# A change to a kernel

A Trainium2 kernel in raw Bass. Each change is traced through the code before it is run; then its result is given, and at the end why.

## The inputs

From the reference program:

~~~python
D_MODEL = 2048
BATCH = 1
SEQ = 256
DEPTH = 2
N_A = DEPTH // 2
N_B = DEPTH - N_A
POOL_WINDOWS = (2, 4, 8, 16)
N_POOL_GROUPS = len(POOL_WINDOWS)
POOL_GROUP = D_MODEL // N_POOL_GROUPS
N_HEADS = 16
QK_NOPE_DIM = 128
QK_ROPE_DIM = 64
QK_DIM = QK_NOPE_DIM + QK_ROPE_DIM
V_DIM = 128
Q_LORA_RANK = 512
KV_LORA_RANK = 512
ROPE_BASE = 10000.0
ATTN_SCALE = 1.0 / math.sqrt(QK_DIM)
Q_BLOCK = 128
FFN_MULT = 256
D_FF = ((8 * D_MODEL + 3 * FFN_MULT - 1) // (3 * FFN_MULT)) * FFN_MULT
NORM_EPS = 1e-6
POS_OFFSET_MAX = 4096
kernel_name = "yoco_pool_mla_hybrid"
_drawn_inputs = setup_inputs
def setup_inputs(seed: int = 0) -> dict:
    key = jax.random.key(seed)
    ks = jax.random.split(key, 24)
    f32 = jnp.float32
    def dense(k, shape, fan_in):
        return jax.random.normal(k, shape, f32) * (fan_in ** -0.5)
    def gain(k, shape):
        return 1.0 + 0.05 * jax.random.normal(k, shape, f32)
    x = jax.random.normal(ks[0], (BATCH, SEQ, D_MODEL), f32)
    positions = (jax.random.randint(ks[1], (BATCH, 1), 0, POS_OFFSET_MAX, dtype=jnp.int32)
                 + jnp.arange(SEQ, dtype=jnp.int32)[None, :])
    return {
        "x": x,
        "positions": positions,
        "pool_norm": gain(ks[2], (N_A, D_MODEL)),
        "pool_w": dense(ks[3], (N_A, N_POOL_GROUPS, POOL_GROUP, POOL_GROUP), POOL_GROUP),
        "pool_scale": gain(ks[4], (N_A, D_MODEL)),
        "kv_in_norm": gain(ks[5], (D_MODEL,)),
        "w_kv_a": dense(ks[6], (D_MODEL, KV_LORA_RANK + QK_ROPE_DIM), D_MODEL),
        "kv_latent_norm": gain(ks[7], (KV_LORA_RANK,)),
        "w_kv_b": dense(ks[8], (KV_LORA_RANK, N_HEADS * (QK_NOPE_DIM + V_DIM)), KV_LORA_RANK),
        "attn_norm": gain(ks[9], (N_B, D_MODEL)),
        "w_q_a": dense(ks[10], (N_B, D_MODEL, Q_LORA_RANK), D_MODEL),
        "q_latent_norm": gain(ks[11], (N_B, Q_LORA_RANK)),
        "w_q_b": dense(ks[12], (N_B, Q_LORA_RANK, N_HEADS * QK_DIM), Q_LORA_RANK),
        "w_o": dense(ks[13], (N_B, N_HEADS * V_DIM, D_MODEL), N_HEADS * V_DIM),
        "ffn_norm": gain(ks[14], (DEPTH, D_MODEL)),
        "w_gate": dense(ks[15], (DEPTH, D_MODEL, D_FF), D_MODEL),
        "w_up": dense(ks[16], (DEPTH, D_MODEL, D_FF), D_MODEL),
        "w_down": dense(ks[17], (DEPTH, D_FF, D_MODEL), D_FF),
        "final_norm": gain(ks[18], (D_MODEL,)),
    }
def setup_inputs(seed=0):
    import zlib
    import numpy as np
    out = dict(_drawn_inputs(seed))
    spreads = {}
    factors = {'kv_in_norm': 5.579, 'kv_latent_norm': 5.946, 'attn_norm': 8.0, 'q_latent_norm': 8.0}
    for name, (base, spread) in spreads.items():
        noise = np.random.default_rng([zlib.crc32(name.encode()), seed]).standard_normal(out[name].shape)
        drawn = base * np.exp(spread * noise) if base else spread * noise
        out[name] = __import__('jax').numpy.asarray(drawn.astype(out[name].dtype))
    for name, factor in factors.items():
        out[name] = (out[name] * factor).astype(out[name].dtype)
    return out
~~~

## The kernel

This version passes the check below. Parts that the changes do not touch are left out, as marked.

~~~python
from contextlib import ExitStack
import numpy as np
import concourse.bass as bass
from concourse import mybir
F32 = mybir.dt.float32
F32R = mybir.dt.float32r
I32 = mybir.dt.int32
ALU = mybir.AluOpType
ACT = mybir.ActivationFunctionType
P = 128
SEQ = 256
D_MODEL = 2048
# ... lines 13 to 32 left out
LAYER_GROUPS, LAYER_PLAIN = sum(STAGE_GROUPS), sum(STAGE_PLAIN)
HALF = max(STAGE_TILES)
MIX_STEPS = 18
GROUPS_FROM = 20
SETTLE = 8
ROPE_AT = tuple(range(40, 92, 4))
TURN_AFTER = 6
TAIL = 8
W11_LAG = 5
FH = STAGE_TILES[-1]
RING_SLOTS = 8
STREAM_SLOTS = 3
SPLIT_SLOTS = 4
TILES = 8
KTS = DT // 4
WIDE = 2 * P
COLS = 4 * P
LAST = D_MODEL // COLS
LAST_DT = DT - COLS // P
KPC = 2
LAST_CHUNKS = FH // KPC
Y_CUTS = (0, D_MODEL // 8, D_MODEL * 3 // 8, D_MODEL * 5 // 8, D_MODEL * 13 // 16, D_MODEL)
V_PIECES, A_PIECES = (0, 1, 2), (3, 4)
BODY = RING_SLOTS
C_IDENT = 0
C_MASK = C_IDENT + P
C_FREQ = C_MASK + 2 * P
C_SIGN = C_FREQ + 1
C_COLS = C_SIGN + 1
SPILL = P + PAD
BAND_IN = SPILL + P
# ... lines 64 to 70 stand in the diff
    out, done = [], 0
    for k, item in enumerate(a):
        out.append(item)
        upto = (k + 1) * len(b) // len(a)
        out += b[done:upto]
        done = upto
    return out
def up_order():
    seven = [[("S", sum(STAGE_GROUPS[:s]) + g, r, c) for g in range(STAGE_GROUPS[s]) for r in PRODUCTS for c in range(2)]
             for s in range(STAGES)]
    plain = [[("P", sum(STAGE_PLAIN[:s]) + p, c) for p in range(STAGE_PLAIN[s]) for c in range(4)] for s in range(STAGES)]
    early = plain[0][GROUPS_FROM:]
    order = plain[0][:GROUPS_FROM] + evenly(early, seven[1][:len(early)])
    seven[1] = seven[1][len(early):]
    for s in range(1, STAGES):
        down = [("D", s - 1, d) for d in range(DT)]
        last = plain[s][-TAIL:] if s == STAGES - 1 else []
        rest = plain[s][:len(plain[s]) - len(last)]
        first = min(len(rest), SETTLE // 3)
        order += evenly(seven[s][:SETTLE - first], rest[:first])
        order += evenly(seven[s][SETTLE - first:], evenly(down, rest[first:])) + last
    return order
UP_ORDER = up_order()
UPS = [f"up{layer}" for layer in range(LAYERS)]
DOWNS = [f"down{layer}" for layer in range(LAYERS)]
def stage_of(before, k):
    return next(s for s in range(STAGES) if k < sum(before[:s + 1]))
def plain_tile(p):
    s = stage_of(STAGE_PLAIN, p)
    return s, 2 * STAGE_GROUPS[s] + p - sum(STAGE_PLAIN[:s])
def group_tile(g):
# ... lines 102 to 107 left out
    ups = len(UP_ORDER)
    for name, nc_, nt in (
        ("pool", 2 * GROUPS, DT),
        ("up0", ups, 0), ("down0", DT, DT),
        ("qa", 2 * LT, LT), ("kva", 2 * LT, LT), ("kpe", 2, 2),
        ("heads", 4 * HG, 8 * HG), ("wo", 2 * DT, DT),
        ("up1", ups, 0), ("down1", LAST_DT, LAST_DT), ("last", LAST_CHUNKS, 2),
    ):
        chunks[name], tiles[name] = c, t
        c, t = c + nc_, t + nt
    chunks["end"] = c
    return chunks, tiles
CHUNK, TILE = chunk_plan()
def up_layer(n):
    for layer in range(LAYERS):
        if CHUNK[UPS[layer]] <= n < CHUNK[DOWNS[layer]]:
            return layer
    return None
def up_step(n):
    layer = up_layer(n)
    return None if layer is None else UP_ORDER[n - CHUNK[UPS[layer]]]
STREAM_AT = [CHUNK[up] + k for up in UPS for k, s in enumerate(UP_ORDER) if s[0] != "S"]
STREAM_NO = {n: k for k, n in enumerate(STREAM_AT)}
GROUP_AT = {(layer * LAYER_GROUPS + s[1], s[2], s[3]): CHUNK[UPS[layer]] + k
            for layer in range(LAYERS) for k, s in enumerate(UP_ORDER) if s[0] == "S"}
def raw_slot(n):
    s = up_step(n)
    if s is None:
        return n % RING_SLOTS
    if s[0] != "S":
        return RING_SLOTS + STREAM_NO[n] % STREAM_SLOTS
    return quarter_slot(READS[s[2]], s[3])
# ... lines 140 to 146 stand in the diff
    loads, first = [], CHUNK[UPS[layer]]
    for k, s in enumerate(UP_ORDER):
        n = first + k
        if s[0] != "S":
            before = STREAM_NO[n] - STREAM_SLOTS
            free = STREAM_AT[before] if before >= 0 else 0
            loads.append((max(free, first - 1), n, ("chunk", n)))
    for g in range(layer * LAYER_GROUPS, (layer + 1) * LAYER_GROUPS):
        for w in QUARTERS:
            for c in range(2):
                if g > layer * LAYER_GROUPS:
                    free = freed_by(g - 1, w, c) + (W11_LAG if w == "W11" else 0)
                elif w in ("W22", "W21"):
                    free = first + MIX_STEPS + SPLIT_SLOTS
                else:
                    free = first - 1
                loads.append((max(free, wanted_by(g, w, c) - 14, first - 1), wanted_by(g, w, c), ("quarter", g, w, c)))
    return [load for _, _, load in sorted(loads, key=lambda x: x[:2])]
UP_LOADS = [up_loads(layer) for layer in range(LAYERS)]
def load_numbers():
    numbers, count, order = {}, [0] * (RING_SLOTS + STREAM_SLOTS), []
    for n in range(CHUNK["end"]):
        layer = up_layer(n)
        if layer is None:
            order.append(("chunk", n))
        elif n == CHUNK[UPS[layer]]:
            order += UP_LOADS[layer]
    for load in order:
        s = raw_slot(load[1]) if load[0] == "chunk" else quarter_slot(*load[2:])
        count[s] += 1
        numbers[load] = count[s]
    return numbers
LOAD_NO = load_numbers()
# ... lines 180 to 192 left out
def made(n):
    return n + 1 - CHUNK["up0"]
def plus(n, i, per):
    return n if i is None else i * per + n
def trunk(nc, xT, positions, consts, bands, gains, pool_first, pool_w, w_kv_a, w_k_pe, w_q_a, w_kv_k, w_kv_v, w_q_nope, w_q_pe,
          w_o, w_stream, w_group, w_down, w_last, final_gain, out):
    with ExitStack() as ctx:
        def sem(name):
            return ctx.enter_context(nc.semaphore(name))
# ... lines 202 to 213 left out
        root = sb("root", [P, SEQ])
        rstd = sb("rstd", [P, SEQ])
        square = sb("square", [P, SEQ])
# ... lines 217 to 221 left out
        part = sb("part", [P, 4, WIDE])
# ... lines 223 to 253 left out
        kpe = at("kpe", [P, 3, SEQ], F32R, region_at + 28 * KB)
        heads = at("heads", [P, HG, 2, 2 * SEQ], F32R, region_at + 32 * KB)
        prob = at("prob", [P, 2, 3 * P], F32, scratch_at)
        probT = at("probT", [P, 2, 2, 3 * P], F32R, scratch_at + 3 * KB)
        stat = at("stat", [P, 2, 8], F32, scratch_at + 9 * KB)
        y = at("y", [P, 2, D_MODEL], F32, region_at)
        gain_row = at("gain_row", [P, D_MODEL], F32, region_at + 16 * KB)
        last_stat = at("last_stat", [P, 2, LAST + 5], F32, region_at + 24 * KB)
        angle, turns = sin[:, :], cos[:, :]
        def square_of(t):
            return (cross, sums)[t % 4 // 2][:, t % 2, :]
        def product_bank(g, s):
            return (4, 6, 2, 6)[g] + s
        def mix_bank(t):
            return ((0, 1, 4, 5), (0, 1, 4, 5), (2, 3, 4, 5), (6, 7, 4, 5))[t // GT][t % GT]
        def rope_bank(g):
            return SCORES if g == 0 else (TILE["heads"] + 8 * g) % 4
        END_CUTS = (0, COLS // 2, COLS)
        END_BANKS = (7, TILE[DOWNS[-1]] % 4)
        def last_bank(q, s):
            return 4 + 2 * (q % 2) + s
        ps = ctx.enter_context(nc.psum_tensor("ps", [P, 8, 512], F32))
        SCORES, HEADS_OUT, STATS = 4, 6, 7
        PAIR = 6
        MIXES = ("P5", "P6", "P7", "P3")
        def chain_bank(g):
            return 4 + g % 2
        x_landed = [sem(f"x_landed{q}") for q in range(4)]
        x_part = [sem(f"x_part{q}") for q in range(2)]
        w_part = [sem(f"w_part{q}") for q in range(2)]
        const_landed = sem("const_landed")
# ... lines 285 to 291 stand in the diff
        fourth_sum = [sem(f"fourth_sum{c}") for c in range(2)]
        mix_summed = sem("mix_summed")
        mix_hi = sem("mix_hi")
        mix_ready = sem("mix_ready")
        row_root_ready = sem("row_root_ready")
        row_rstd_ready = sem("row_rstd_ready")
        part_copied = sem("part_copied")
        part_summed = sem("part_summed")
        part_gated = sem("part_gated")
        part_product = sem("part_product")
        part_turned = sem("part_turned")
        group_hi = sem("group_hi")
        group_ready = sem("group_ready")
        hi_ready = sem("hi_ready")
        lo_ready = sem("lo_ready")
        chunks_used = sem("chunks_used")
        evacuated = sem("evacuated")
        xg_hi = sem("xg_hi")
        xg_ready = sem("xg_ready")
        cross_ready = sem("cross_ready")
        sums_ready = sem("sums_ready")
        gate_ready = sem("gate_ready")
        product_ready = sem("product_ready")
        act_hi = sem("act_hi")
        act_ready = sem("act_ready")
        squares_added = sem("squares_added")
        stats_summed = sem("stats_summed")
        root_ready = sem("root_ready")
        rstd_ready = sem("rstd_ready")
        squares_ready = sem("squares_ready")
        quarter_ready = sem("quarter_ready")
# ... lines 323 to 373 left out
        p_step = sem("p_step")
        block = ctx.enter_context(nc.Block())
        KV, Q = 0, 1
        INIT = 3
        def ended(layer, k, product):
            if 0 <= k < len(UP_ORDER) and UP_ORDER[k][0] == "S" and UP_ORDER[k][2:] == (product, 1):
                return layer * LAYER_GROUPS + UP_ORDER[k][1]
            return None
        def tile_ended(layer, k):
            if 0 <= k < len(UP_ORDER) and UP_ORDER[k][0] == "P" and UP_ORDER[k][2] == 3:
                return layer * LAYER_PLAIN + UP_ORDER[k][1]
            return None
        def down_ended(k):
            if 0 <= k < len(UP_ORDER) and UP_ORDER[k][0] == "D":
                return UP_ORDER[k][2]
            return None
        def times(k):
            last = len(UP_ORDER) - 1
            return range(k, k + 1) if k < last else range(last, last + 6)
        def done_at(layer, k):
            return CHUNK[UPS[layer]] + k + 1
        def plain_bank(p):
            layer, p = divmod(p, LAYER_PLAIN)
            second = p % 2 if p < STAGE_PLAIN[0] else p == LAYER_PLAIN - 1
            return (TILE[UPS[layer]] + 2 * second) % 4
        def down_bank(layer, before):
            return (TILE[UPS[layer]] + 2) % 4 + before % 2
        def plain_slot(p):
            return act_slot(*plain_tile(p % LAYER_PLAIN))
        def group_slot(g):
            return act_slot(*group_tile(g % LAYER_GROUPS))
# ... lines 405 to 411 stand in the diff
                s = n % RING_SLOTS
                before = n - RING_SLOTS
                if before >= 0 and up_layer(before) is not None:
                    assert i is None
                    g = (up_layer(before) + 1) * LAYER_GROUPS - 1
                    w, c = QUARTERS[s // 2], s % 2
                    if w == "W11":
                        sp.wait_ge(fourth_sum[c], 16 * (g + 1))
                    else:
                        sp.wait_ge(lo_ready, made(freed_by(g, w, c)))
                elif before >= 0:
                    sp.wait_ge(lo_ready, plus(made(before), i, BODY))
                sp.dma_start(raw[:, s, 0:chunk_elems(n)], src).then_inc(landed[s], 16)
            def load_stream(n):
                s, before, e = raw_slot(n), STREAM_NO[n] - STREAM_SLOTS, chunk_elems(n)
                if before >= 0:
                    sp.wait_ge(lo_ready, made(STREAM_AT[before]))
                sp.dma_start(raw[:, s, 0:e], w_stream[STREAM_NO[n], :, 0:e]).then_inc(landed[s], 16)
            def load_quarter(layer, g, w, c):
                s = quarter_slot(w, c)
                if g > layer * LAYER_GROUPS:
                    if w == "W11":
                        sp.wait_ge(fourth_sum[c], 16 * g)
                    else:
                        sp.wait_ge(lo_ready, made(freed_by(g - 1, w, c)))
                else:
                    if layer == 0:
                        sp.wait_ge(chunks_used, s + 1)
                    else:
                        n = CHUNK[UPS[layer]] - 1
                        sp.wait_ge(lo_ready, made(n - (n - s) % RING_SLOTS))
                    if w in ("W22", "W21"):
                        sp.wait_ge(mix_ready, 4 * (layer + 1))
                row = (g * len(QUARTERS) + QUARTERS.index(w)) * 2 + c
                sp.dma_start(raw[:, s, :], w_group[row]).then_inc(landed[s], 16)
# ... lines 447 to 457 left out
            load_part(0, 1, landed[0])
            load_x(2, 4, x_landed[0])
            load_part(1, 0, w_part[1])
            load_part(1, 1, landed[1])
# ... lines 462 to 506 left out
        def _(pe):
# ... lines 508 to 521 left out
            def long_tile(n, t, operand, kts, i=None, per=0, each=None, product=product3, first=0, chunks=2):
                for c in range(chunks):
                    pe.wait_ge(lo_ready, plus(made(n + c), i, BODY))
# ... lines 525 to 532 left out
            def first_tiles(n, t, xg_before, chunks=range(4)):
                for c in chunks:
                    half, m = c // 2, c % 2
                    pe.wait_ge(lo_ready, made(n + c))
# ... lines 537 to 559 left out
            def pool_product(g, half):
                c = 2 * g + half
                for j in range(2):
                    kt = 2 * half + j
                    pe.wait_ge(w_part[c] if c < 2 and j == 0 else landed[c], 16)
# ... lines 565 to 577 left out
            def mix(g):
                pe.wait_ge(z_ready, 2 * g + 2)
                for j in range(GT):
# ... lines 581 to 584 left out
                    first_hi, first_lo = (z[:, g % 2, 0, part, j * P:(j + 1) * P] for part in range(2))
                    second_hi, second_lo = (z[:, g % 2, 1, part, j * P:(j + 1) * P] for part in range(2))
# ... lines 587 to 608 left out
            def plain_chunk(layer, k):
# ... lines 610 to 612 left out
                pe.wait_ge(lo_ready, made(n))
                if half == 0:
                    if p == 1:
                        pe.wait_ge(evacuated, TILE[UPS[layer]])
                    elif p < STAGE_PLAIN[0]:
                        pe.wait_ge(plain_out, layer * LAYER_PLAIN + p - 1)
                    elif p == LAYER_PLAIN - 1:
# ... lines 620 to 626 left out
            def down_chunk(layer, k):
                _, s, d = UP_ORDER[k]
                n, before = CHUNK[UPS[layer]] + k, downs_before(layer, k)
                pe.wait_ge(lo_ready, made(n))
# ... lines 631 to 638 left out
            def group_chunk(layer, k):
# ... lines 640 to 642 left out
                pe.wait_ge(lo_ready, made(n))
                if c == 0:
                    if r == "P1" and g >= 2:
                        pe.wait_ge(part_product, 4 * (g - 1))
                    elif r == "P5":
# ... lines 648 to 650 left out
                    elif r == "P6":
                        pe.wait_ge(part_copied, 3 * g + 1)
                    elif r == "P7":
                        pe.wait_ge(part_copied, 3 * g + 3)
                    elif r == "P2":
                        pe.wait_ge(part_copied, 3 * g + 2)
                    elif r == "P3":
                        pe.wait_ge(part_summed, 3 * g + 1)
                    elif r == "P4":
                        pe.wait_ge(part_summed, 3 * g + 2)
                if r in ("P5", "P3"):
                    dst = ps[:, PAIR, 0:WIDE]
                elif r == "P2":
# ... lines 664 to 666 left out
                for j in range(KTS):
                    kt = c * KTS + j
                    if r in MIXES:
                        x_hi, x_lo = (mix_hi_lo[:, MIXES.index(r), kt, part, :] for part in range(2))
                    else:
                        first = P if r == "P4" else 0
                        of = kt if r == "P1" else TILES + kt
                        x_hi, x_lo = (xg[:, of, part * SEQ + first:part * SEQ + first + P] for part in range(2))
                    wh, wl = (w[:, s, j * WIDE:(j + 1) * WIDE] for w in (w_hi, w_lo))
                    pe.matmul(dst, x_hi, wh, start=(kt == 0 and r in ("P1", "P5")), stop=False,
# ... lines 677 to 690 left out
            def act_wait(layer, kt):
# ... lines 692 to 694 left out
                elif kt % 2 == 0:
# ... lines 696 to 703 left out
            def ffn(layer, xg_before, stats):
# ... lines 705 to 711 left out
                for k in range(4, len(UP_ORDER)):
                    if k == 5:
                        sum_over_partitions(stats, by_rows=True)
                    g = ended(layer, k - TURN_AFTER, "P4")
# ... lines 716 to 719 left out
                    elif UP_ORDER[k][0] == "D":
# ... lines 721 to 746 left out
            def key_part(g, i=None):
                n, t = CHUNK["heads"] + 4 * g + 2, TILE["heads"] + 8 * g + 4
                pe.wait_ge(lo_ready, plus(made(n), i, BODY))
# ... lines 750 to 756 left out
            def value_part(g, i=None):
                n, t = CHUNK["heads"] + 4 * g + 3, TILE["heads"] + 8 * g + 6
                s = n % SPLIT_SLOTS
                pe.wait_ge(lo_ready, plus(made(n), i, BODY))
# ... lines 761 to 772 left out
            def query_rope_part(g, i=None):
                n, t = CHUNK["heads"] + 4 * g, TILE["heads"] + 8 * g
                pe.wait_ge(lo_ready, plus(made(n), i, BODY))
# ... lines 776 to 779 left out
            def query_part(g, i=None):
                n, t = CHUNK["heads"] + 4 * g + 1, TILE["heads"] + 8 * g + 2
                pe.wait_ge(lo_ready, plus(made(n), i, BODY))
# ... lines 783 to 834 left out
            def wo_part(c, i=None, each=None):
                n, t = CHUNK["wo"] + c, TILE["wo"] + 4 * (c // BODY) + c % 4
                half = c // 4 % 2
                pe.wait_ge(lo_ready, plus(made(n), i, BODY))
# ... lines 839 to 897 left out
            def last_part(c, s, first=0, end=COLS):
# ... lines 899 to 902 left out
                for j in range(KPC):
                    kt = KPC * c + j
                    hi, lo = (act[:, act_slot(STAGES - 1, kt), part * SEQ + s * P:part * SEQ + (s + 1) * P] for part in range(2))
                    wh, wl = (part[:, w, j * COLS + first:j * COLS + end] for part in (w_hi, w_lo))
# ... lines 907 to 923 left out
            both = LAST_CHUNKS - SPLIT_SLOTS
            for c in range(both):
                pe.wait_ge(lo_ready, made(CHUNK["last"] + c))
                last_part(c, 0)
                end_part(c).then_inc(chunks_used, 1)
                if c == 0:
                    pe.wait_ge(evacuated, t0 + LAST_DT)
                    turn(LAST - 2, last_bank(LAST - 2, 0))
            for c in range(both, LAST_CHUNKS):
                pe.wait_ge(lo_ready, made(CHUNK["last"] + c))
                mm = last_part(c, 0)
                if c == 0:
                    pe.wait_ge(evacuated, t0 + LAST_DT)
                    turn(LAST - 2, last_bank(LAST - 2, 0))
            mm.then_inc(last_done, 1)
            for c in range(both, LAST_CHUNKS - 1):
                end_part(c).then_inc(chunks_used, 1)
            last_part(LAST_CHUNKS - 1, 1, END_CUTS[0], END_CUTS[1]).then_inc(last_half, 1)
            last_part(LAST_CHUNKS - 1, 1, END_CUTS[1], END_CUTS[2]).then_inc(chunks_used, 1)
        @block.scalar
        def _(sc):
            def split(n, i=None):
                if n >= CHUNK["end"]:
                    return
                e = chunk_elems(n)
                r = raw_slot(n)
                src, step = raw[:, r, 0:e], up_step(n)
                if step is None or step[0] != "S":
                    sc.wait_ge(landed[r], plus(16 * LOAD_NO["chunk", n], i, 16))
                else:
                    g, of, c = up_layer(n) * LAYER_GROUPS + step[1], step[2], step[3]
# ... lines 955 to 961 stand in the diff
                        sc.wait_ge(fourth_sum[c], 16 * (g + 1))
                    else:
                        sc.wait_ge(landed[r], 16 * LOAD_NO["quarter", g, READS[of], c])
                if n >= CHUNK["up0"] + SPLIT_SLOTS:
                    sc.wait_ge(chunks_used, plus(n - SPLIT_SLOTS + 1, i, BODY))
                dst = w_hi[:, n % SPLIT_SLOTS, 0:e]
                nc.scalar.activation(dst, src, ACT.Copy).then_inc(hi_ready, 1)
            def root_of(k, features):
                sc.wait_ge(stats_summed, k)
                if k >= 2:
                    sc.wait_ge(rstd_ready, k - 1)
                nc.scalar.activation(root[:, :], ps[:, STATS, 0:SEQ], ACT.Sqrt, bias=eps[:, :],
                                     scale=1.0 / features).then_inc(root_ready, 1)
            def gained(t, tile_count, col, dst, i=None, per=0):
                sc.wait_ge(evacuated, plus(tile_count, i, per))
                nc.scalar.activation(dst[:, plus(t, i, per), 0:SEQ], x[:, plus(t, i, per), :], ACT.Identity,
                                     scale=gain[:, plus(col + t, i, per), :]).then_inc(xg_hi, 1)
            nc.scalar.dma_start(gain[:, :, :], gains).then_inc(gain_landed, 16)
            sc.wait_ge(init_ready, INIT)
            nc.scalar.activation(stat[:, 0, 7:8], eps[:, :], ACT.Sqrt)
            def pool_gain(q):
                for t in range(GT * q, GT * q + GT):
                    sc.wait_ge(x_part[t] if t < 2 else x_landed[q], 16)
                    nc.scalar.activation(x_pool[:, t, :], x[:, t, :], ACT.Identity,
                                         scale=gain[:, G_POOL + t, :]).then_inc(pool_gained, 1)
            def quarter_square(q):
                sc.wait_ge(x_landed[q], 16)
                nc.scalar.activation(x_square[:, 4 * q:4 * q + 4, :], x[:, 4 * q:4 * q + 4, :],
                                     ACT.Square).then_inc(squares_ready, 1)
            def product_hi(g):
                sc.wait_ge(chunks_used, 2 * g + 2)
# ... lines 993 to 1003 left out
                        sc.wait_ge(squares_added, t - 3)
                    nc.scalar.activation(square_of(t), x[:, t, :], ACT.Square).then_inc(square_made, 1)
            sc.wait_ge(gain_landed, 16)
            pool_gain(0)
            quarter_square(0)
            pool_gain(1)
            quarter_square(1)
            quarter_square(2)
            pool_gain(2)
            quarter_square(3)
            pool_gain(3)
            sc.wait_ge(stats_summed, 1)
            nc.scalar.activation(tok_root[:, :, :], ps[:, 0:2, 0:1], ACT.Sqrt, bias=eps[:, :],
                                 scale=1.0 / D_MODEL).then_inc(root_ready, 1)
            sc.wait_ge(rstd_ready, 1)
            product_hi(0)
            product_hi(1)
            for g in range(GROUPS):
                group_gained(g)
                split(CHUNK["up0"] + g)
                group_squares(g)
                if g < 2:
                    product_hi(g + 2)
            def plain_cross(layer, p, k):
                bank = plain_bank(p)
                sc.wait_ge(chunks_used, done_at(layer, k))
                nc.scalar.activation(cross[:, :, :], ps[:, bank:bank + 2, SEQ:], ACT.Copy).then_inc(cross_ready, 1)
            def plain_gate(p):
                sc.wait_ge(sums_ready, p + 1)
                nc.scalar.activation(gate_act[:, :], sums[:, 0, :], ACT.Silu).then_inc(gate_ready, 1)
            def plain_act(p):
                sc.wait_ge(product_ready, p + 1)
# ... lines 1036 to 1042 stand in the diff
            def part_gate(layer, g, number, at, minus, s):
                sc.wait_ge(row_rstd_ready, layer + 1)
                sc.wait_ge(part_summed, 3 * g + number)
                gate = part_of(g, at)[:, 0:P]
                nc.scalar.activation(gate, gate, ACT.Silu, scale=row_rstd[:, minus, s, :]).then_inc(part_gated, 1)
            def part_gate_last(layer, k, g):
                sc.wait_ge(chunks_used, done_at(layer, k))
                nc.scalar.activation(part[:, 3, 0:P], ps[:, chain_bank(g), 0:P], ACT.Silu,
                                     scale=row_rstd[:, 0, 1, :]).then_inc(part_gated, 1)
            def group_act(g):
                sc.wait_ge(part_turned, g + 1)
                f = group_slot(g)
                nc.scalar.activation(act[:, f:f + 2, 0:SEQ], ps[:, STATS, :].rearrange("p (o t) -> p o t", o=2),
                                     ACT.Copy).then_inc(group_hi, 1)
            def mix_high(layer, number):
                at, src, sign = ((0, 7, 1.0), (2, 6, 1.0), (1, 4, -1.0), (3, 5, 1.0))[number]
                sc.wait_ge(mix_summed, 4 * layer + number + 1)
                nc.scalar.activation(mix_hi_lo[:, at, :, 0, :], raw[:, src, :].rearrange("p (k t) -> p k t", k=TILES),
                                     ACT.Copy, scale=sign).then_inc(mix_hi, 1)
            def ffn(layer, stats):
                for k in range(len(UP_ORDER)):
                    if k == 3:
                        root_of(stats, D_MODEL)
                        rows = ps[:, STATS, SEQ:SEQ + 4].rearrange("p (s o) -> p s o", o=2)[:, :, 0:1]
                        nc.scalar.activation(row_root[:, :, :], rows, ACT.Sqrt, bias=eps[:, :],
                                             scale=1.0 / D_MODEL).then_inc(row_root_ready, 1)
                    if k in (10, 11, 12, 16):
                        mix_high(layer, (10, 11, 12, 16).index(k))
                    for at in times(k):
                        p = tile_ended(layer, at - 2)
                        if p is not None:
# ... lines 1074 to 1080 left out
                        g = ended(layer, at, "P1")
                        if g is not None:
                            part_copy(layer, at, g, 0, ps[:, chain_bank(g), 0:WIDE])
                        g = ended(layer, at, "P5")
                        if g is not None:
                            part_copy(layer, at, g, 2, ps[:, PAIR, 0:WIDE])
                        g = ended(layer, at, "P6")
                        if g is not None:
                            part_copy(layer, at, g, 1, ps[:, chain_bank(g), 0:WIDE])
                        g = ended(layer, at - 1, "P2")
                        if g is not None:
                            part_gate(layer, g, 1, 0, 0, 0)
                        g = ended(layer, at - 1, "P7")
                        if g is not None:
                            part_gate(layer, g, 2, 2, 1, 1)
                        g = ended(layer, at - 1, "P3")
                        if g is not None:
                            part_gate(layer, g, 3, 1, 1, 0)
                        g = ended(layer, at, "P4")
                        if g is not None:
                            part_gate_last(layer, at, g)
                        g = ended(layer, at - TURN_AFTER, "P4")
# ... lines 1103 to 1162 left out
            def pair_hi(g, part, dst, i):
                n, t = CHUNK["heads"] + 4 * g + part, TILE["heads"] + 8 * g + 2 * part
# ... lines 1165 to 1306 left out
        def _(ve):
# ... lines 1308 to 1324 left out
            def split(n, i=None):
# ... lines 1326 to 1329 left out
                ve.wait_ge(hi_ready, plus(made(n), i, BODY))
                nc.vector.tensor_tensor(lo, src, hi.bitcast(F32), ALU.subtract).then_inc(lo_ready, 1)
            def rstd_of(k):
                ve.wait_ge(root_ready, k)
                nc.vector.reciprocal(rstd[:, :], root[:, :]).then_inc(rstd_ready, 1)
# ... lines 1335 to 1340 left out
            def rope_step(j):
# ... lines 1342 to 1346 left out
                elif j == 1:
                    step(nc.vector.tensor_scalar(angle, turns, const[:, C_FREQ:C_FREQ + 1], None, ALU.mult))
                elif j == 2:
                    step(nc.vector.tensor_scalar(turns, angle, 1.0 / (2.0 * np.pi), None, ALU.mult))
                elif j == 3:
                    step(nc.vector.tensor_scalar(turns, turns, magic, None, ALU.add))
                elif j == 4:
                    step(nc.vector.tensor_scalar(turns, turns, -magic, None, ALU.add))
                elif j < 10:
# ... lines 1356 to 1361 left out
                elif j == 10:
                    step(nc.vector.tensor_scalar(angle, angle, pi_low, -pi_low, ALU.min, ALU.max))
                elif j == 11:
# ... lines 1365 to 1379 left out
            ve.wait_ge(root_ready, 1)
            nc.vector.reciprocal(tok_rstd[:, :, :], tok_root[:, :, :]).then_inc(rstd_ready, 1)
            ve.wait_ge(rstd_ready, 1)
            def product_lo(g):
                for s in range(2):
                    ve.wait_ge(z_hi, 2 * g + s + 1)
                    nc.vector.scalar_tensor_tensor(
                        z[:, g % 2, s, 1, :], ps[:, product_bank(g, s), :], tok_rstd[:, s, :],
                        z[:, g % 2, s, 0, :].bitcast(F32), ALU.mult, ALU.subtract).then_inc(z_ready, 1)
            def pool_out(t):
                ve.wait_ge(mixed, t + 1)
                nc.vector.scalar_tensor_tensor(x[:, t, :], ps[:, mix_bank(t), 0:SEQ], gain[:, G_SCALE + t, :],
                                               x[:, t, :], ALU.mult, ALU.add).then_inc(evacuated, 1)
            product_lo(0)
            product_lo(1)
            for g in range(GROUPS):
                for t in range(GT * g, GT * g + GT):
                    pool_out(t)
                for t in range(GT * g, GT * g + GT):
                    gained(t, G_FFN0, xg, t + 1)
                split(CHUNK["up0"] + g)
                if g < 2:
                    product_lo(g + 2)
            def add_quarter(g, w, c, done):
                src, dst = quarter_slot(w, c), quarter_slot("W11", c)
                ve.wait_ge(landed[src], 16 * LOAD_NO["quarter", g, w, c])
                nc.vector.tensor_tensor(raw[:, dst, :], raw[:, dst, :], raw[:, src, :], ALU.add).then_inc(done, 1)
            def split_up(n):
                split(n)
                step = up_step(n)
                if step is None or step[0] != "S":
                    return
# ... lines 1412 to 1419 stand in the diff
                nc.vector.tensor_tensor(sums[:, :, :], ps[:, bank:bank + 2, 0:SEQ], cross[:, :, :],
                                        ALU.add).then_inc(plain_out, 1)
                ve.wait_ge(plain_out, p + 1)
                r = rstd[:, :].rearrange("p (o t) -> p o t", o=1).broadcast_to([P, 2, SEQ])
                nc.vector.tensor_tensor(sums[:, :, :], sums[:, :, :], r, ALU.mult).then_inc(sums_ready, 1)
            def plain_product(p):
                ve.wait_ge(gate_ready, p + 1)
                nc.vector.tensor_tensor(product[:, :], gate_act[:, :], sums[:, 1, :], ALU.mult).then_inc(product_ready, 1)
            def plain_act(p):
                f = plain_slot(p)
                ve.wait_ge(act_hi, p + 1)
                nc.vector.tensor_tensor(act[:, f, SEQ:], product[:, :], act[:, f, 0:SEQ].bitcast(F32),
                                        ALU.subtract).then_inc(act_ready, 1)
            def part_sum(layer, k, g, copied, at, src):
                ve.wait_ge(chunks_used, done_at(layer, k))
                ve.wait_ge(part_copied, 3 * g + copied)
                nc.vector.tensor_tensor(part_of(g, at), src, part_of(g, at), ALU.add).then_inc(part_summed, 1)
            def part_times(g, number, at, minus, s):
                ve.wait_ge(part_gated, 4 * g + number)
                to = part_of(g, at)
                up = ps[:, chain_bank(g), P:WIDE] if at == 3 else to[:, P:]
                nc.vector.scalar_tensor_tensor(to[:, P:], up, row_rstd[:, minus, s, :], to[:, 0:P],
                                               ALU.mult, ALU.mult).then_inc(part_product, 1)
            def group_act(g):
                ve.wait_ge(group_hi, g + 1)
                f = group_slot(g)
                nc.vector.tensor_tensor(act[:, f:f + 2, SEQ:], ps[:, STATS, :].rearrange("p (o t) -> p o t", o=2),
                                        act[:, f:f + 2, 0:SEQ].bitcast(F32), ALU.subtract).then_inc(group_ready, 1)
            def down_out_of(layer, k, d):
                bank, xd = down_bank(layer, downs_before(layer, k)), x[:, d, :]
                ve.wait_ge(chunks_used, done_at(layer, k))
                step(nc.vector.tensor_tensor(xd, ps[:, bank, 0:SEQ], xd, ALU.add))
# ... lines 1452 to 1468 left out
            def mix_step(layer, k):
# ... lines 1470 to 1472 left out
                elif k == 7:
                    corner(layer, 6, 0, 1)
                elif k == 8:
                    corner(layer, 7, TILES, 1)
                elif k == 9:
                    mix_sum(layer, 0, 7, 7, 6, ALU.subtract)
                elif k == 10:
                    mix_sum(layer, 1, 6, 4, 6, ALU.subtract)
                elif k == 11:
                    mix_sum(layer, 2, 4, 4, 7, ALU.add)
                elif k == 12:
                    mix_low(layer, 0)
                elif k == 13:
                    corner(layer, 5, TILES, 0)
                elif k == 14:
                    mix_low(layer, 1)
                elif k == 15:
                    mix_sum(layer, 3, 5, 4, 5, ALU.subtract)
                elif k == 16:
                    mix_low(layer, 2)
                elif k == MIX_STEPS - 1:
# ... lines 1494 to 1505 left out
            def ffn(layer, stats, xg_before=None):
                for k in range(len(UP_ORDER)):
# ... lines 1508 to 1514 left out
                    for at in times(k):
# ... lines 1516 to 1524 left out
                        g = ended(layer, at, "P2")
                        if g is not None:
                            part_sum(layer, at, g, 1, 0, ps[:, PAIR, WIDE:])
                        g = ended(layer, at, "P7")
                        if g is not None:
                            part_sum(layer, at, g, 2, 2, ps[:, chain_bank(g), 0:WIDE])
                        g = ended(layer, at, "P3")
                        if g is not None:
                            part_sum(layer, at, g, 3, 1, ps[:, PAIR, 0:WIDE])
                        g = ended(layer, at - 2, "P2")
                        if g is not None:
                            part_times(g, 1, 0, 0, 0)
                        g = ended(layer, at - 2, "P7")
                        if g is not None:
                            part_times(g, 2, 2, 1, 1)
                        g = ended(layer, at - 2, "P3")
                        if g is not None:
                            part_times(g, 3, 1, 1, 0)
                        g = ended(layer, at - 1, "P4")
                        if g is not None:
                            part_times(g, 4, 3, 0, 1)
                        g = ended(layer, at - TURN_AFTER - 1, "P4")
# ... lines 1547 to 1578 left out
            def lat_rstd_of(number):
                ve.wait_ge(root_ready, 4 + number)
                nc.vector.reciprocal(lat_rstd[:, :], root[:, :]).then_inc(rstd_ready, 1)
# ... lines 1582 to 1640 left out
            def pair_lo(g, part, dst, i):
                t = TILE["heads"] + 8 * g + 2 * part
                ve.wait_ge(pair_hi_ready, plus(2 * g + part, i, 4))
# ... lines 1644 to 1690 left out
            def slot(g, i=None):
                n = CHUNK["heads"] + 4 * g
                if g == 0:
                    ve.wait_ge(lo_ready, made(n - 2 + SPLIT_SLOTS))
# ... lines 1695 to 1798 left out
        def _(gp):
            steps = [0, None, 0]
            def step(ins):
                steps[0] += 1
                ins.then_inc(p_step, 1)
                gp.wait_ge(p_step, plus(steps[0], steps[1], steps[2]))
# ... lines 1805 to 1808 left out
            gp.wait_ge(ones_ready, 1)
            gp.wait_ge(init_ready, INIT)
            for k, groups in enumerate((slice(0, 1), slice(1, GROUPS))):
                gp.wait_ge(band_landed[k], 16)
# ... lines 1813 to 1816 left out
                gp.wait_ge(band_ready, 3 * k + 2)
# ... lines 1818 to 1820 left out
            def add_square(k, src, d, i=None):
                step(nc.gpsimd.tensor_tensor(square[:, :], src, src, ALU.mult))
                nc.gpsimd.tensor_tensor(square_sum[:, :], square_sum[:, :], square[:, :],
                                        ALU.add).then_inc(squares_added, 1)
                gp.wait_ge(squares_added, plus(squares_before(k) + d + 1, i, 4))
            def start_sum(k):
                gp.wait_ge(stats_summed, k)
                step(nc.gpsimd.memset(square_sum[:, :], 0.0))
            def stream_squares(k, phase):
                start_sum(k)
                def tile(d, i=None):
                    gp.wait_ge(evacuated, plus(TILE[phase] + d + 1, i, 4))
                    add_square(k, x[:, plus(d, i, 4), :], d, i)
                start = steps[0]
                with gp.Fori(0, DT // 4 - 1) as i:
                    steps[1:] = [i, 4]
                    for d in range(4):
                        tile(d, i)
                steps[:] = [start + DT - 4, None, 0]
                for d in range(DT - 4, SQUARED[k - 1]):
                    tile(d)
            def latent_squares(k, number):
                start_sum(k)
                for d in range(SQUARED[k - 1]):
                    gp.wait_ge(lat_sum, 2 * number + d // 2 + 1)
                    if (number, d) == (0, 2):
                        gp.wait_ge(xg_ready, 3 * DT)
                    add_square(k, lat_raw[:, d, :], d)
            def split(n):
                gp.wait_ge(hi_ready, made(n))
                e, s = chunk_elems(n), n % SPLIT_SLOTS
                nc.gpsimd.tensor_tensor(w_lo[:, s, 0:e], raw[:, n % RING_SLOTS, 0:e], w_hi[:, s, 0:e].bitcast(F32),
                                        ALU.subtract).then_inc(lo_ready, 1)
            def add_quarter(into, of, c, done):
                gp.dma_start(raw[:, quarter_slot(into, c), :], raw[:, quarter_slot(of, c), :],
                             accum_op=ALU.add).then_inc(done, 16)
# ... lines 1857 to 1866 stand in the diff
                if t == DT - 6:
                    gp.wait_ge(lo_ready, GROUPS)
                gp.wait_ge(square_made, t + 1)
                nc.gpsimd.tensor_tensor(square_sum[:, :], square_sum[:, :], square_of(t),
                                        ALU.add).then_inc(squares_added, 1)
                gp.wait_ge(squares_added, t + 1)
            group_sums(0)
            stream_squares(2, DOWNS[0])
            latent_squares(3, 0)
            gp.wait_ge(rstd_ready, 3)
            upright, turned_rows = slice(0, ROPE), slice(ROPE, P)
            step(nc.gpsimd.tensor_tensor(key_table[upright, :], cos[upright, :], rstd[upright, :], ALU.mult))
            nc.gpsimd.tensor_tensor(key_table[turned_rows, :], sin[turned_rows, :], rstd[turned_rows, :],
                                    ALU.mult).then_inc(key_factors, 1)
            gp.wait_ge(key_factors, 1)
            gp.wait_ge(chunks_used, CHUNK["kva"])
            step(nc.gpsimd.memset(kpe[:, 1:, :].bitcast(F32), 0.0))
            latent_squares(4, 1)
            n = CHUNK["qa"] + 16 + SPLIT_SLOTS
            gp.wait_ge(lo_ready, made(n - 1))
            split(n)
            gp.wait_ge(evacuated, TILE["heads"] + 2)
            step(nc.gpsimd.tensor_tensor(cross[:, 0, :], cross[:, 0, :], sin[:, :], ALU.mult))
            nc.gpsimd.tensor_tensor(gate_act[:, :], gate_act[:, :], cross[:, 0, :], ALU.add).then_inc(rope_done, 1)
            gp.wait_ge(key_swapped, 2)
            nc.gpsimd.tensor_tensor(key_raw[:, :], key_raw[:, :], product[:, :], ALU.add).then_inc(key_turned, 1)
            def rotate(g, i=None):
                gp.wait_ge(evacuated, plus(TILE["heads"] + 8 * g + 2, i, 16))
                step(nc.gpsimd.tensor_tensor(cross[:, g % 2, :], cross[:, g % 2, :], sin[:, :], ALU.mult))
                nc.gpsimd.tensor_tensor(gate_act[:, :], gate_act[:, :], cross[:, g % 2, :],
                                        ALU.add).then_inc(rope_done, 1)
            rotate(1)
            start = steps[0]
            with gp.Fori(0, HG // 2 - 1) as i:
# ... lines 1901 to 1928 left out
def kernel(**inputs):
# ... lines 1930 to 1943 left out
    for layer in range(LAYERS):
        for k, step in enumerate(UP_ORDER):
# ... lines 1946 to 1951 left out
            else:
                _, p, c = step
                s, f = plain_tile(p)
                of_up, part = c // 2, c % 2
                if p == 0:
                    of_up, part = part, of_up
                w = halves[("w_gate", "w_up")[of_up]][layer, part, :, :, starts[s] + f]
                row[:, :] = w.transpose(1, 0, 2).reshape(P, TILES * P)
        for g in range(LAYER_GROUPS):
            s, f = group_tile(g)
            for quarter in QUARTERS:
                part, second = int(quarter[1]) - 1, int(quarter[2]) - 1
                w = np.stack([halves[name][layer, part, :, :, starts[s] + f + second] for name in ("w_gate", "w_up")], axis=2)
# ... lines 1965 to 2001 left out
~~~

## The check

Each version is built for the chip and then run in the instruction-level simulator with its race detector on. The run must end, and the outputs must be finite and agree with the reference within bounds. A version can fail by a data race, a semaphore race, a deadlock, NaN or inf, wrong values, a read of memory that it has not written, or a refusal by the build. The simulator fills memory that was never written with NaN and refuses most reads of bytes that still belong to an earlier tile.

## Change 1, to the kernel above

~~~diff
--- before.py
+++ after.py
@@ -64,7 +64,7 @@
 B_FIRST, B_SECOND, B_LOW, B_COLS = 0, SEQ, SEQ + P, SEQ + P + PAD
 G_POOL, G_SCALE, G_KV, G_ATTN, G_FFN0, G_FFN1, G_FINAL, G_LKV, G_LQ, G_COLS = (
     0, DT, 2 * DT, 3 * DT, 4 * DT, 5 * DT, 6 * DT, 7 * DT, 7 * DT + LT, 7 * DT + 2 * LT)
-PRODUCTS = ("P1", "P5", "P6", "P2", "P7", "P3", "P4")
+PRODUCTS = ("P1", "P5", "P2", "P6", "P7", "P3", "P4")
 QUARTERS = ("W11", "W12", "W22", "W21")
 READS = {"P1": "W11", "P5": "W11", "P6": "W11", "P2": "W21", "P7": "W12", "P3": "W22", "P4": "W21"}
 def evenly(a, b):
@@ -140,7 +140,7 @@
 def quarter_slot(w, c):
     return 2 * QUARTERS.index(w) + c
 def freed_by(g, w, c):
-    return GROUP_AT[g, {"W11": "P2", "W12": "P7", "W22": "P3", "W21": "P4"}[w], c]
+    return GROUP_AT[g, {"W11": "P6", "W12": "P7", "W22": "P3", "W21": "P4"}[w], c]
 def wanted_by(g, w, c):
     return GROUP_AT[g, {"W11": "P1", "W12": "P1", "W22": "P5", "W21": "P2"}[w], c]
 def up_loads(layer):
@@ -285,7 +285,7 @@
         gain_landed = sem("gain_landed")
         landed = [sem(f"landed{s}") for s in range(RING_SLOTS + STREAM_SLOTS)]
         first_sum = sem("first_sum")
-        second_sum = sem("second_sum")
+        second_sum = [sem(f"second_sum{c}") for c in range(2)]
         plain_out = sem("plain_out")
         down_out = sem("down_out")
         third_sum = [sem(f"third_sum{c}") for c in range(2)]
@@ -405,7 +405,9 @@
         def downs_before(layer, k):
             return layer * (STAGES - 1) * DT + sum(s[0] == "D" for s in UP_ORDER[:k])
         def part_of(g, at):
-            return square[:, :] if at == 0 and g % 2 else part[:, at, :]
+            if g % 2 and at in (0, 2):
+                return (square if at == 0 else root)[:, :]
+            return part[:, at, :]
         @block.sync
         def _(sp):
             def load(n, src, i=None):
@@ -955,7 +957,7 @@
                     if of == "P5":
                         sc.wait_ge(first_sum, 2 * g + c + 1)
                     elif of == "P6":
-                        sc.wait_ge(second_sum, 2 * g + c + 1)
+                        sc.wait_ge(second_sum[c], 16 * (g + 1))
                     elif of == "P7":
                         sc.wait_ge(third_sum[c], 16 * (g + 1))
                     elif of == "P4":
@@ -1036,7 +1038,7 @@
                 nc.scalar.activation(act[:, plain_slot(p), 0:SEQ], product[:, :], ACT.Copy).then_inc(act_hi, 1)
             def part_copy(layer, k, g, at, src):
                 sc.wait_ge(chunks_used, done_at(layer, k))
-                turned_before = g - 1 if at == 0 else g
+                turned_before = g if at == 1 else g - 1
                 if turned_before >= 1:
                     sc.wait_ge(part_turned, turned_before)
                 nc.scalar.activation(part_of(g, at), src, ACT.Copy).then_inc(part_copied, 1)
@@ -1412,8 +1414,6 @@
                 g = up_layer(n) * LAYER_GROUPS + step[1]
                 if step[2] == "P1":
                     add_quarter(g, "W12", step[3], first_sum)
-                elif step[2] == "P5":
-                    add_quarter(g, "W22", step[3], second_sum)
             def plain_sums(p):
                 bank = plain_bank(p)
                 ve.wait_ge(cross_ready, crossed[0] + p % LAYER_PLAIN + 1)
@@ -1857,10 +1857,13 @@
             def group_sums(layer):
                 for g in range(layer * LAYER_GROUPS, (layer + 1) * LAYER_GROUPS):
                     for c in range(2):
-                        gp.wait_ge(second_sum, 2 * g + c + 1)
+                        gp.wait_ge(landed[quarter_slot("W22", c)], 16 * LOAD_NO["quarter", g, "W22", c])
+                        gp.wait_ge(lo_ready, made(GROUP_AT[g, "P5", c]))
+                        add_quarter("W11", "W22", c, second_sum[c])
+                    for c in range(2):
                         add_quarter("W12", "W22", c, third_sum[c])
                     for c in range(2):
-                        gp.wait_ge(lo_ready, made(GROUP_AT[g, "P2", c]))
+                        gp.wait_ge(lo_ready, made(GROUP_AT[g, "P6", c]))
                         add_quarter("W21", "W11", c, fourth_sum[c])
             start_sum(1)
             for t in range(DT):
~~~

### Trace

1. Hunks in order.
   - `PRODUCTS`: P2 moves ahead of P6. Chunk order, `UP_ORDER` and `GROUP_AT` change.
   - `freed_by`: "W11" maps to P6. This touches load sorting and release steps.
   - `second_sum`: one semaphore becomes two, indexed by c.
   - `part_of`: for odd g, at 2 is `root`, while at 0 remains `square`.
   - Scalar split of P6: waits for `second_sum[c]` at 16*(g+1).
   - `part_copy`: at 2 waits for `part_turned` g-1 instead of g.
   - Vector: the add of W22 into W11 is removed.
   - `group_sums`: GpSimd gains waits on `landed` and `lo_ready`, plus two accumulating DMAs. The fourth sum waits on P6.

2. Positions inside a group, counting only S steps: P1 0,1; P5 2,3; P2 4,5; P6 6,7; P7 8,9; P3 10,11; P4 12,13. Formerly P6 had 4,5 and P2 had 6,7. The new `freed_by` for W11 therefore gives the same numbers as before. Only `wanted_by` for W21 moves, from 6,7 to 4,5.

3. Can the sync queue block itself? A load sorts by max(free, wanted-14, first-1). W21 of group g is free at P4 of g-1, position 12, and wanted at 14+4 = 18, so free precedes wanted even without interleaved steps. W11 is free at 6+5 = 11 and wanted at 14. A waiting load depends on steps no later than its key. The loads those steps need have keys below their own wanted step, so they are already issued. For the first group, W22 and W21 have key first+22. If P and S alternate after step 20, P5 starts near 25 and P2 near 29. `mix_ready` is produced by step 17, with splits four ahead to 21. No cycle appears.

4. W11 data. `add_quarter(g, "W12", step[3], first_sum)` still follows the P1 split. P5 on scalar waits for `first_sum` 2g+c+1, and its vector split waits for `hi_ready`. GpSimd then waits for `lo_ready` at `made(GROUP_AT[g, "P5", c])`. At that count both reads of W11 for P5 and the vector write of first_sum have finished. The DMA that rewrites W11 is ordered after all three.

5. Is W22 present? The removed vector add carried a wait on `landed[src]`. The new line waits for `landed[quarter_slot("W22", c)]` at 16*LOAD_NO. For c=0 and 1 these are slots 4 and 5. Another load to that slot waits for P3's `lo_ready`. P3's scalar split follows P7's, which waits for `third_sum[c]`, whose DMA GpSimd issues after this landed wait. No other increment can meet the wait.

6. third_sum formerly inherited safety from second_sum. It adds W22 into W12. W12's landing and its read by first_sum are both implied by the P5 `lo_ready` wait, since scalar waited for first_sum before P5. The second and third DMAs both read W22 but write W11 and W12 separately. The Trainium skill's DMA page warns that an accumulate can lose another write to the same bytes, and that queue order gives no order. Here the destinations differ.

7. fourth_sum reads W11 and writes W21. `lo_ready` for P6 implies scalar saw `second_sum[c]` complete, so W11 is final. P2 reads plain W21 and now precedes P6, so the cumulative count covers that read too. P4 waits for fourth_sum through the scalar split. A W11 reload waits for `fourth_sum[c]` at 16*g. This closes for g=0, a middle group and the last, because the cumulative values use global g.

8. Counts: each `second_sum[c]` gains 16 once per g. P6 for g=0 waits for 16, g=1 for 32, and layer 1 continues. The next DMA needs the next group's P5, which follows P6 on scalar, so two are never in flight on one semaphore. GpSimd does not need P6 before issuing second_sum, so that circle is open.

9. PSUM. P5 starts bank 6 columns 0:256. The P2 sum reads bank 6 columns from WIDE. P2 lacks `start`; P5's start cleared the whole bank's bits and P2 follows it, so its first write overwrites. P3 later accumulates over P5. P1, P6, P7 and P4 share the chain bank, 4 or 5, in unchanged relative order. The partial sums read at each stop are therefore the same.

10. Bank overlap: P2 waits for `part_copied` 3g+2. Copies are still issued P1, P5, P6, so 3g+2 is P5's copy out of bank 6. P6 waits for 3g+1, P1's copy. P7 waits for 3g+3, P6's copy. P3 waits for `part_summed` 3g+1, P2's sum. P7's sum still precedes P3's. Each count names the right instruction.

11. Could PE wait for itself? P2 c=0 is five positions after P4's end of g-1, but the turn comes six after. With the old wait, P5's copy would need `part_turned` g before PE could turn. The new code waits for g-1 there. P6's copy still needs g; P6 ends eight positions after P4's end and P7 is the first to need that copy, so the turn is already issued. Group 0 waits for nothing; g=1 P6 waits for 1; g=2 P5 waits for 1.

12. Part buffers: at 2, group g shares storage with g-2, and `part_turned` ≥ g-1 means g-2 is turned. At 1, storage is reused every group and the wait is g. `root` is [P, SEQ], 256 columns, equal to WIDE.

13. Does `root` hold something live? `root_of` writes it at k=3, and the vector reciprocal consumes it before later `sums_ready` counts that scalar has met before any group begins near step 21. After the layer, scalar's `group_act(g)` has waited for `part_turned` g+1 of every group, so the next `root_of` follows the last reading. Silu, sum and product all use `part_of`. The PE turn lines are left out, so whether they go through `part_of` is not visible.

14. Gates: P2's sum, gate and product remain first in `part_summed`, `part_gated` and `part_product`. Gate 1 at position 6 follows group g-1's P4 gate at position -1, so 4g+1 is still right. Product 1 at position 7 needs that gate, and the turn of g-1 needs only products through 4g, made by position 0. This stays acyclic.

15. Operands: the DMA is GpSimd-issued F32 accumulation between raw slots, as third_sum's is; the Trainium skill's DMA page assigns accumulate to that path. One semaphore is added and no SBUF.

16. The riskiest new access is the accumulating write to W11. It is closed by the P5 `lo_ready` wait before it and P6's `second_sum[c]` wait after it. The reuse of `root` is closed by `part_turned`, with the unseen turn lines as remaining doubt. The forecast is a pass.

Verdict before the run: it passes the check (chance of passing: 86 in 100).

### Result

The version passed the check. It also gave the right result on a Trainium2 chip.

## Why change 1 passed

A near version deadlocked:

~~~text
DeadlockException: Deadlock detected!
simulate(): machine quiescent with 32 timeline(s) still parked — deadlock:
  core 0 I-14292: parked on SemWait { wait: SyncWait { sync_type: semaphore, id: 139, ant_name: Some("part_turned"), wait_mode: sem_ge_imm, wait_value: Some(1), wait_reg: None }, receive_overhead_ns: 8 }
  core 0 I-18079: parked on SemWait { wait: SyncWait { sync_type: semaphore, id: 142, ant_name: Some("hi_ready"), wait_mode: sem_ge_imm, wait_value: Some(54), wait_reg: None }, receive_overhead_ns: 7 }
[cut]
~~~

From that version to this one:

~~~diff
--- before.py
+++ after.py
@@ -406,5 +406,7 @@
             return layer * (STAGES - 1) * DT + sum(s[0] == "D" for s in UP_ORDER[:k])
         def part_of(g, at):
-            return square[:, :] if at == 0 and g % 2 else part[:, at, :]
+            if g % 2 and at in (0, 2):
+                return (square if at == 0 else root)[:, :]
+            return part[:, at, :]
         @block.sync
         def _(sp):
@@ -1037,5 +1039,5 @@
             def part_copy(layer, k, g, at, src):
                 sc.wait_ge(chunks_used, done_at(layer, k))
-                turned_before = g - 1 if at == 0 else g
+                turned_before = g if at == 1 else g - 1
                 if turned_before >= 1:
                     sc.wait_ge(part_turned, turned_before)
~~~

The change moves P2 ahead of P6, and that is where it could most easily have broken. Counted in seven-product steps, P2 with c = 0 stands at 14 + 4 = 18 against P4's end at 13, a distance of 5; before the change it was 7. PE turns a group `TURN_AFTER = 6` steps after P4's end, and P2 waits for `part_copied` 3g + 2, which is P5's copy. If that copy itself needs group g - 1 turned, P2 and the turn can wait on each other.

The near version had `turned_before = g - 1 if at == 0 else g`, so P5's copy (at 2) for g = 1 waited for `part_turned` 1. The message shows a wait for `part_turned` 1 parked. P6's copy for g = 1 and `group_act(0)` wait for the same count, but of these only the wait of P5's copy differs in the version that passed. Another wait is parked on `hi_ready` 54, a split the parked scalar queue had not made. PE's own wait is cut from the message, so P2's `part_copied` wait is the likely third link.

Here `turned_before = g if at == 1 else g - 1` removes that wait for g = 1. For later groups it asks only for the turn one group earlier. The looser wait is safe because `part_of` alternates at 2 between `part` and `root`, so a copy overwrites group g - 2, which `part_turned` g - 1 covers. The rule comes from the code's waits and queue order; the message confirms the hang.

The trace in hindsight. The forecast was right. Step 11 decided it: P2 five positions after P4's end, the turn six after, and the copy's old wait between them. Step 12 gives the other half, the two-group reuse of storage. Step 11 counts seven-product steps only, while `UP_ORDER` mixes in plain and down steps whose counts are not printed, so the exact spacing at the hang is open. Step 3's "splits four ahead to 21" and step 13's turn operands rest on left-out lines; for this program, the passing simulator run and the correct chip result leave no visible fault there. Steps 4 to 8 close the moved W11 sum through the P5 `lo_ready` wait and the P6 `second_sum[c]` wait.

To carry over. When products are reordered on an in-order queue, recount the distance from each moved wait to later work on that queue that its producer needs; if a buffer-reuse wait is loosened to break the cycle, check that the storage alternates often enough to cover it.
